# A change to a kernel

A Trainium2 kernel in Tile for eight cores. Each change is traced through the code before it is run; then its result is given, and at the end why.

## The inputs

From the reference program:

~~~python
D_MODEL = 1024
BATCH = 1
SEQ = 256
DEPTH = 1
GDN_HEADS = 8
GDN_DK = 128
GDN_DV = 128
GDN_CONV = 4
GDN_CHUNK = 64
NSA_HEADS = 8
NSA_GROUPS = 2
NSA_DH = 128
CMP_BLOCK = 32
CMP_STRIDE = 16
CMP_HIDDEN = 256
SEL_BLOCK = 64
SEL_TOPN = 16
WINDOW = 512
NSA_Q_BLOCK = 32
FORCE_BONUS = 1000.0
REL_BUCKETS = 32
REL_MAX_DIST = 1024
FFN_HIDDEN = ((8 * D_MODEL + 3 * 256 - 1) // (3 * 256)) * 256
NORM_EPS = 1e-6
GDN_QK_W = GDN_HEADS * GDN_DK
GDN_V_W = GDN_HEADS * GDN_DV
NSA_W = NSA_HEADS * NSA_DH
NSA_KV_W = NSA_GROUPS * NSA_DH
IN_SPLITS = (GDN_QK_W, GDN_QK_W, GDN_V_W, GDN_V_W, GDN_HEADS, GDN_HEADS,
             NSA_W, 6 * NSA_KV_W, 3 * NSA_HEADS, 2 * D_MODEL)
IN_WIDTH = sum(IN_SPLITS)
kernel_name = "hybrid_gdn_nsa_gated_merge_swiglu"
_drawn_inputs = setup_float32
def setup_float32(seed: int = 0) -> dict:
    key = jax.random.key(0)
    ks = jax.random.split(key, 21)
    L = DEPTH
    f32 = jnp.float32
    def nrm(k, shape, scale):
        return jax.random.normal(k, shape, f32) * scale
    dt = jnp.exp(jax.random.uniform(ks[5], (L, GDN_HEADS), f32, math.log(1e-3), math.log(1e-1)))
    return {
        "x": nrm(ks[0], (BATCH, SEQ, D_MODEL), 1.0),
        "norm1_w": 1.0 + nrm(ks[1], (L, D_MODEL), 0.02),
        "w_in": nrm(ks[2], (L, D_MODEL, IN_WIDTH), D_MODEL ** -0.5),
        "conv_w": nrm(ks[3], (L, GDN_CONV, 2 * GDN_QK_W + GDN_V_W), GDN_CONV ** -0.5),
        "a_log": jnp.log(jax.random.uniform(ks[4], (L, GDN_HEADS), f32, 1.0, 16.0)),
        "dt_bias": dt + jnp.log(-jnp.expm1(-dt)),
        "gdn_norm_w": 1.0 + nrm(ks[6], (L, GDN_DV), 0.02),
        "cmp_pe": nrm(ks[7], (L, 2, CMP_BLOCK, NSA_DH), 0.02),
        "cmp_w1": nrm(ks[8], (L, 2, CMP_BLOCK * NSA_DH, CMP_HIDDEN), (CMP_BLOCK * NSA_DH) ** -0.5),
        "cmp_w2": nrm(ks[9], (L, 2, CMP_HIDDEN, NSA_DH), CMP_HIDDEN ** -0.5),
        "q_norm_w": 1.0 + nrm(ks[10], (L, NSA_DH), 0.02),
        "k_norm_w": 1.0 + nrm(ks[11], (L, 3, NSA_DH), 0.02),
        "rel_bias": nrm(ks[12], (REL_BUCKETS, NSA_HEADS), 0.5),
        "w_proj_a": nrm(ks[13], (L, GDN_V_W, D_MODEL), GDN_V_W ** -0.5),
        "w_proj_b": nrm(ks[14], (L, NSA_W, D_MODEL), NSA_W ** -0.5),
        "w_out": nrm(ks[15], (L, D_MODEL, D_MODEL), D_MODEL ** -0.5),
        "norm2_w": 1.0 + nrm(ks[16], (L, D_MODEL), 0.02),
        "w_gate": nrm(ks[17], (L, D_MODEL, FFN_HIDDEN), D_MODEL ** -0.5),
        "w_up": nrm(ks[18], (L, D_MODEL, FFN_HIDDEN), D_MODEL ** -0.5),
        "w_down": nrm(ks[19], (L, FFN_HIDDEN, D_MODEL), FFN_HIDDEN ** -0.5),
    }
def setup_float32(seed=0):
    import zlib
    import numpy as np
    out = dict(_drawn_inputs(seed))
    spreads = {}
    factors = {'norm1_w': 4.28,
     'gdn_norm_w': 8.0,
     'cmp_pe': 43.521,
     'q_norm_w': 8.0,
     'k_norm_w': 8.0,
     'norm2_w': 13.517,
     'rel_bias': 4.98}
    for name, (base, spread) in spreads.items():
        noise = np.random.default_rng([zlib.crc32(name.encode()), seed]).standard_normal(out[name].shape)
        drawn = base * np.exp(spread * noise) if base else spread * noise
        out[name] = jnp.asarray(drawn.astype(out[name].dtype))
    for name, factor in factors.items():
        out[name] = (out[name] * factor).astype(out[name].dtype)
    return out
def setup_inputs():
    return {k: jnp.asarray(v).astype(jnp.bfloat16) for k, v in setup_float32(0).items()}
~~~

## The kernel

This version passes the check below. Parts that the changes do not touch are left out, as marked.

~~~python
import numpy as np
import ml_dtypes
import concourse.bass as bass
import concourse.tile as tile
from concourse import mybir
AF = mybir.ActivationFunctionType
OP = mybir.AluOpType
AX = mybir.AxisListType
F32 = mybir.dt.float32
BF = mybir.dt.bfloat16
NEG = -1e30
EPS = 1e-6
GROUPS = [list(range(8))]
BUCKET_EDGES = [16, 21, 27, 35, 46, 59, 77, 99, 128, 166, 216]
def input_shard_spec():
    ax = ("core_a", "core_b", "hbm")
    return {
        "a_log": (None, ax),
        "dt_bias": (None, ax),
        "rel_bias": (None, ax),
        "norm2_w": (None, ax),
        "cmp_pe": (None, "core_b", "hbm", None),
# ... lines 23 to 30 left out
class _InOrder:
    def __init__(self, tc, eng):
        self._tc, self._eng, self._last = tc, eng, None
    def pin(self, ins):
        if self._last is not None:
            self._tc.add_manual_dep(
                ins,
                self._last.name,
                mybir.DependencyInfo(mybir.DependencyClass.NoSync, mybir.DependencyReason.DATA),
                reason="program order",
            )
        self._last = ins
# ... lines 43 to 45 left out
            def index():
                block = self._tc.nc.cur_bb.bb.instructions
                seen = len(block)
                r = f()
                for ins in list(block)[seen:]:
                    self.pin(ins)
                return r
            return index
        def call(*a, **k):
            r = f(*a, **k)
            if r is not None and hasattr(r, "ins"):
                self.pin(r.ins)
            return r
        return call
def _consts():
# ... lines 61 to 66 left out
    def blk(n):
        return (i[:, None] // n) == (i[None] // n)
    m8 = blk(8)
    m32 = blk(32) & ~blk(8)
    m128 = ~blk(32)
    valid = np.zeros((128, 2))
    valid[:, 0] = i >= 31
    valid[:, 1] = 1
    mlo8 = np.where(m8 & (i[:, None] > i[None]), 0.0, NEG)
    big = np.concatenate([anti, upper, mask_lo, mask_up, mlo8, m32, m128, valid], 1)
    dist = 255 - np.arange(512)
    d = np.maximum(dist, 0)
# ... lines 79 to 82 left out
def kernel(tc, ins, outs):
    nc = tc.nc
    V, S, T, G, SY = (_InOrder(tc, e) for e in (nc.vector, nc.scalar, nc.tensor, nc.gpsimd, nc.sync))
# ... lines 86 to 93 left out
    ):
        def t_(shape, dt, name):
            return sb.tile(shape, dt, name=name)
        def pg(name, dt=F32, n=512):
            return ps.tile([128, n], dt, name=name, tag="g", bufs=4)
        def pn(name, dt=F32, n=512):
            return ps.tile([128, n], dt, name=name, tag="n", bufs=4)
        def send(cc, dst, src, recv, mode, pattern, sizes):
            inc = cc.remote_dma_broadcast_einops(dst, src, remote_sem=recv, sizes=sizes, **{mode: pattern})
            trig = next(i for i in reversed(nc.cur_bb.bb.instructions) if "RemoteDMABroadcast" in type(i).__name__ or "Broadcast" in type(i).__name__)
            G.pin(trig)
            return inc
        def exchange(name, dst, src, mode="repeat", pattern="R p f -> S p R f", sizes=None):
            with tc.collective(replica_groups=GROUPS, shared_outs=[dst], sems=1, stream=name) as cc:
                (recv,) = cc.sems
                inc = send(cc, dst, src, recv, mode, pattern, sizes)
                cc.wait_inc(recv, inc, acquire=[dst])
        def exchange2(name, pairs, pattern, sizes):
            dsts = [d for d, _ in pairs]
            with tc.collective(replica_groups=GROUPS, shared_outs=dsts, sems=1, stream=name) as cc:
                (recv,) = cc.sems
                inc = sum(send(cc, d, p, recv, "repeat", pattern, sizes) for d, p in pairs)
                cc.wait_inc(recv, inc, acquire=dsts)
        AGP = ("repeat", "R (q k) f -> S (R q) k f", {"k": 8})
# ... lines 118 to 139 left out
        gdram = nc.dram_tensor("gdram", [1, 512], BF)
        grow = t_([1, 512], BF, "grow")
        c1src = ins["cmp_w1"][0, 0].rearrange("(r p) c -> p r c", p=128)
        def wload(tile_ap, off, n=128):
            SY.dma_start(out=tile_ap, in_=w_in[0, :, bass.ds(off, n)].rearrange("(k p) c -> p k c", p=128))
        SY.dma_start(out=x[0][:], in_=ins["x"][0, 0:128, :])
        S.dma_start(out=x[1][:], in_=ins["x"][0, 128:256, :])
        S.dma_start(out=ident[:], in_=id_d[:])
        spid = SY.partition_id()
        S.dma_start(out=va[:], in_=ins["norm1_w"][:, :].rearrange("o (k p) -> (o k) p", p=128))
        S.preload_act_table_set("natural_log_exp_and_others")
        G.dma_start(out=hp2[:, 0:1], in_=ins["a_log"][:, :].to_broadcast([128, 1]))
        G.dma_start(out=hp2[:, 1:2], in_=ins["dt_bias"][:, :].to_broadcast([128, 1]))
# ... lines 153 to 155 left out
        SY.dma_start(
            out=vc_[:],
            in_=ins["conv_w"][0].rearrange("t (s c) -> t s c", s=3)[:, :, bass.ds(spid * 128, 128)],
        )
        SY.dma_start(out=cb[:], in_=big_d[:])
# ... lines 161 to 178 left out
        def loads_b():
            SY.dma_start(out=gdram[:, :], in_=grow[:])
            SY.dma_start(out=hk[:], in_=bass.AP(gdram[:, :].tensor, 0, [[1, 128], [1, 384]]))
        wz = t_([128, 512], BF, "wz")
        V.memset(wz[:], 0.0)
# ... lines 184 to 190 left out
        tpid = T.partition_id()
        gpid = G.partition_id()
        pads = []
        for nm_ in "kqv":
# ... lines 195 to 205 left out
        m128 = cb[:, 768:896]
        valid = cb[:, 896:898]
        def rsqrt(out_ap, in_ap, n):
            G.tensor_tensor(out=out_ap, in0=in_ap, in1=mhalf[0:in_ap.shape[0], 0:n], op=OP.pow)
        def warm(n):
            wp = pg("warm")
            for _ in range(n):
                T.matmul(wp[:], lhsT=wz[:, 0:128], rhs=wz[:], start=True, stop=True)
# ... lines 214 to 226 left out
        def xsl(k):
            b, i = slot[k]
            return xps[b][:, i * 256:(i + 1) * 256]
# ... lines 230 to 234 left out
        vx = t_([128, 2], F32, "vx")
        V.tensor_scalar(vx[:], ssx[:], 1.0 / 1024, EPS, OP.mult, OP.add)
        rsqrt(rstd[:], vx[:], 2)
        G.dma_start(out=vb[4:5, :], in_=ins["k_norm_w"][0, bass.ds((gpid % 4) // 2 + 1, 1), :])
        for k in (4, 5, 6):
            S.activation(hT[:, k, :], xsl(k), AF.Copy, scale=n1T[:, k:k + 1])
        for k in (0, 1, 2, 3):
            V.tensor_scalar(hT[:, k, :], xsl(k), n1T[:, k:k + 1], None, OP.mult)
# ... lines 243 to 252 left out
        for r in range(4, 8):
            S.activation(cdg[:, r, :], ident[:], AF.Copy, scale=cwT[:, r:r + 1])
        for r in range(0, 4):
            G.tensor_scalar(cdg[:, r, :], ident[:], cwT[:, r:r + 1], None, OP.mult)
# ... lines 257 to 260 left out
        for r in range(8, 12):
            G.tensor_scalar(cdg[:, r, :], ident[:], cwT[:, r:r + 1], None, OP.mult)
        G.tensor_copy(hTh[:], hT[:, :, bass.ds(gpid % 2 * 128, 128)])
        G.tensor_copy(rstdh[:], rstd[:, bass.ds(gpid % 2, 1)])
        xs = t_([128, 2, 128], BF, "xs")
        def proj(w, part=None, pp=None):
            pp = pn("pp") if pp is None else pp
            ks = korder if part is None else korder[4 * part:4 * part + 4]
            for k in ks:
                T.matmul(pp[:, 0:256], lhsT=w[:, k, :], rhs=hT[:, k, :], start=(k == korder[0]), stop=(k == korder[-1]))
            return pp if part == 0 else pp[:, 0:256]
# ... lines 272 to 282 left out
        za = t_([128, 2], F32, "za")
        V.tensor_scalar(za[:], abf[:, :, bass.ds(vpid, 1)].rearrange("p a o -> p (a o)"), hp2[:, 1:2], None, OP.add)
        nab = t_([128, 2], F32, "nab")
        V.scalar_tensor_tensor(nab[:], za[:], -1.0, za[:], OP.mult, OP.min)
# ... lines 287 to 298 left out
        def conv(pad, tap0):
            cp = pg("cp")
            for i in range(4):
                T.matmul(cp[:, 0:256], lhsT=cdg[:, tap0 + i, :], rhs=pad[:, i:i + 256], start=(i == 0), stop=(i == 3))
            return cp[:, 0:256]
        def silu2(cp, out_ap, nm):
            th = wk.tile([128, 256], F32, name="th" + nm, tag="th", bufs=3)
            S.activation(th[:], cp, AF.Tanh, scale=0.5)
            V.scalar_tensor_tensor(out_ap, th[:], 1.0, cp, OP.add, OP.mult)
        cpk = conv(pads[0], 4)
        ppq = proj(wq_, 1, ppq)
        sp = t_([128, 2], F32, "sp")
        V.scalar_tensor_tensor(sp[:], za[:], 0.0, lz[:], OP.max, OP.add)
        gd = t_([128, 2], F32, "gd")
        V.tensor_scalar(gd[:], sp[:], nega[:, 0:1], None, OP.mult)
# ... lines 314 to 316 left out
        gsel = t_([128, 2, 4], F32, "gsel")
        V.tensor_copy(gsel[:, :, 0:1], abf[:, :, bass.ds(vpid + 8, 1)])
        V.tensor_copy(gsel[:, :, 1:4], abf[:, :, bass.ds(vpid * 3 + 24, 3)])
        silu2(cpk, kqT[:, 0, :], "k")
        sqkq = t_([128, 2, 256], BF, "sqkq")
# ... lines 322 to 329 left out
        def masked(m):
            return m.unsqueeze(1).to_broadcast([128, 2, 128])
        dlo8 = t_([128, 2, 128], F32, "dlo8")
        V.tensor_tensor(dlo8[:], rwv, masked(mlo8), OP.add)
        V.tensor_tensor(pads[1][:, 3:259], ppq, rbc[:], OP.mult)
        kkp = pn("kkp")
# ... lines 336 to 341 left out
        sgt = t_([128, 2, 4], F32, "sgt")
        S.activation(sgt[:], gsel[:], AF.Tanh, scale=0.5)
        ppv = proj(wv_, None, pg("ppv"))
        cpq = conv(pads[1], 0)
        dlo = t_([128, 2, 128], F32, "dlo")
        dup = t_([128, 2, 128], F32, "dup")
        sg = t_([128, 2, 4], F32, "sg")
        ssk = t_([128, 2], F32, "ssk")
        rks = t_([128, 2], F32, "rks")
# ... lines 351 to 353 left out
        for c in range(2):
            S.activation(dlo8[:, c, :], dlo8[:, c, :], AF.Exp, bias=gc[:, c:c + 1])
        V.tensor_scalar(sg[:], sgt[:], 0.5, 0.5, OP.mult, OP.add)
        sgv = t_([128, 2], F32, "sgv")
        V.tensor_scalar(ssk[:], ssp[:, 0:2], 4 * EPS, None, OP.add)
        V.reciprocal(rks[:], ssk[:])
        V.tensor_tensor(arow[:], sg[:, :, 0], rks[:], OP.mult)
        rsqrt(rk[:], ssk[:], 2)
        Am = t_([128, 2, 128], BF, "Am")
# ... lines 363 to 365 left out
        NT = t_([128, 2, 128], BF, "NT")
# ... lines 367 to 369 left out
        thq = wk.tile([128, 256], F32, name="thq", tag="th", bufs=3)
        S.activation(thq[:], cpq, AF.Tanh, scale=0.5)
        for c in range(2):
            V.scalar_tensor_tensor(A8[:, c, :], kkv[:, c, 0, :], arow[:, c:c + 1], dlo8[:, c, :], OP.mult, OP.mult)
# ... lines 374 to 387 left out
        eq = t_([128, 2], F32, "eq")
        vec = t_([128, 21], F32, "vec")
        gw2 = t_([128, 1], F32, "gw2")
        zs = t_([128, 2, 128], F32, "zs")
        wpa = t_([128, 8, 128], BF, "wpa")
# ... lines 393 to 397 left out
        def gate(ap):
            G.memset(ap, 0.0)
        def loads_kv():
            gate(wmg[0:1, 0, 0, 0:1])
            wload(wmg[:, :, 0, :], spid * 128 + 6696)
        def loads_cmp():
            gate(wmg[0:1, 0, 1, 0:1])
            wload(wmg[:, :, 1, :], spid * 128 + 7720)
            SY.dma_start(out=wpb[:], in_=ins["w_proj_b"][0].rearrange("(p k) c -> p k c", k=8))
            SY.dma_start(out=wpa[:], in_=ins["w_proj_a"][0].rearrange("(p k) c -> p k c", k=8))
            SY.dma_start(out=wot[:], in_=ins["w_out"][0].rearrange("(p k) c -> p k c", k=8))
            SY.dma_start(out=wfg[:], in_=ins["w_gate"][0].rearrange("(k p) c -> p k c", p=128))
            SY.dma_start(out=wfu[:], in_=ins["w_up"][0].rearrange("(k p) c -> p k c", p=128))
            loads_down(0)
        def loads_down(m):
            mm = 128 if m < 2 else 96
            wd = ins["w_down"][0].rearrange("(r h) c -> h r c", h=352)
            if m > 0:
                gate(wfd[0:1, m, 0, 0:1])
            SY.dma_start(out=wfd[0:mm, m, :, :], in_=wd[m * 128:m * 128 + mm, :, :])
# ... lines 418 to 422 left out
        def ftile(n=128):
            ft[0] += 1
            return wk.tile([128, n], BF, name=f"f{ft[0]}", tag=f"f{n}", bufs=14)
        def cp_(c, out_ap, in_ap, scale=None):
            if c == 0:
                if scale is None:
                    V.tensor_copy(out_ap, in_ap)
                else:
                    V.tensor_scalar(out_ap, in_ap, scale, None, OP.mult)
            elif scale is None:
                S.copy(out_ap, in_ap)
            else:
                S.activation(out_ap, in_ap, AF.Copy, scale=scale)
        def gdn():
            N = [A8[:, c, :] for c in range(2)]
# ... lines 438 to 474 left out
            for c in range(2):
# ... lines 476 to 482 left out
                if c == 0:
                    G.tensor_tensor(brk[:], sg[:, :, 0], rk[:], OP.mult)
                    G.tensor_scalar(hbrk[:], brk[:], 0.5, None, OP.mult)
                yield
# ... lines 487 to 498 left out
            for c in range(2):
# ... lines 500 to 507 left out
                if c == 1:
                    tkp = pg("tkp", BF, 1024)
                    T.transpose(tkp[:, 0:128], kqT[:, 0, 0:128], ident[:])
                    for c in range(2):
                        T.transpose(tkp[:, (1 + c) * 128:(2 + c) * 128], v2T[:, c * 128:(c + 1) * 128], ident[:])
                    S.activation(rv[:, 0, :], tkp[:, 128:256], AF.Copy, scale=hbrk[:, 0:1])
                    S.activation(rv[:, 1, :], tkp[:, 256:384], AF.Copy, scale=hbrk[:, 1:2])
                    S.activation(kdec[:], tkp[:, 0:128], AF.Copy, scale=ekd[:, 0:1])
                yield
            p = pg("r7")
            xt = X2[0][:, 128:256]
            T.matmul(p[:, 0:128], lhsT=xt, rhs=A128[:, 0, :], start=True, stop=True)
            T.matmul(p[:, 128:256], lhsT=A128[:, 0, :], rhs=xt, start=True, stop=True)
            n0 = ftile(256)
            u0 = ftile(128)
            V.tensor_scalar(n0[:], p[:, 0:256], -1.0, None, OP.mult)
            pu = pg("r7u")
            T.matmul(pu[:, 0:128], lhsT=xt, rhs=rv[:, 0, :], start=True, stop=True)
            S.copy(u0[:], pu[:, 0:128])
            yield
            p1 = pg("r7b")
            xt1 = X2[1][:, 128:256]
            T.matmul(p1[:, 0:128], lhsT=xt1, rhs=A128[:, 1, :], start=True, stop=True)
            T.matmul(p1[:, 128:256], lhsT=A128[:, 1, :], rhs=xt1, start=True, stop=True)
            n1 = ftile(256)
            S.activation(n1[:], p1[:, 0:256], AF.Copy, scale=-1.0)
            yield
            p = pg("r8")
            T.matmul(p[:, 128:256], lhsT=n0[:, 0:128], rhs=n0[:, 128:256], start=True, stop=True)
            T.matmul(p[:, 0:128], lhsT=ident[:], rhs=u0[:], start=True, stop=False)
            T.matmul(p[:, 0:128], lhsT=n0[:, 128:256], rhs=u0[:], start=False, stop=True)
            w0 = ftile(256)
            V.tensor_copy(w0[:], p[:, 0:256])
            yield
            p1 = pg("r8b")
            T.matmul(p1[:, 256:384], lhsT=n1[:, 0:128], rhs=n1[:, 128:256], start=True, stop=True)
            T.matmul(p1[:, 0:256], lhsT=ident[:], rhs=X2[1][:], start=True, stop=False)
            T.matmul(p1[:, 0:128], lhsT=n1[:, 128:256], rhs=X2[1][:, 0:128], start=False, stop=False)
            T.matmul(p1[:, 128:256], lhsT=X2[1][:, 0:128], rhs=n1[:, 128:256], start=False, stop=True)
            yx = ftile(384)
            S.copy(yx[:], p1[:, 0:384])
            yield
            vn = t_([128, 2, 128], BF, "vn")
            p = pg("r9")
            T.matmul(p[:, 0:128], lhsT=ident[:], rhs=w0[:, 0:128], start=True, stop=False)
            T.matmul(p[:, 0:128], lhsT=w0[:, 128:256], rhs=w0[:, 0:128], start=False, stop=True)
            V.tensor_copy(vn[:, 0, :], p[:, 0:128])
            yield
            p1 = pg("r9b")
            T.matmul(p1[:, 0:128], lhsT=ident[:], rhs=yx[:, 128:256], start=True, stop=False)
            T.matmul(p1[:, 0:128], lhsT=yx[:, 0:128], rhs=yx[:, 256:384], start=False, stop=True)
            xt1 = ftile(128)
            S.copy(xt1[:], p1[:, 0:128])
            yield
            stp = pg("stp")
            T.matmul(stp[:, 0:128], lhsT=kdec[:], rhs=vn[:, 0, :], start=True, stop=True)
            st = t_([128, 128], BF, "st")
            V.tensor_copy(st[:], stp[:, 0:128])
            otp = pg("otp")
            T.matmul(otp[:, 0:128], lhsT=Pm[:, 0, :], rhs=vn[:, 0, :], start=True, stop=True)
            o0 = t_([128, 128], F32, "o0")
            S.copy(o0[:], otp[:, 0:128])
            yield
            sso = t_([128, 2], F32, "sso")
            vo = t_([128, 2], F32, "vo")
            ro = t_([128, 2], F32, "ro")
            qse = t_([128, 128], F32, "qse")
            def norm_out(c, o):
                j2 = wk.tile([128, 128], BF, name="junko", tag="junko")
                S.activation(j2[:], o, AF.Square, accum_out=sso[:, c:c + 1])
                G.tensor_scalar(vo[:, c:c + 1], sso[:, c:c + 1], 1.0 / 128, eq[:, c:c + 1], OP.mult, OP.add)
                rsqrt(ro[:, c:c + 1], vo[:, c:c + 1], 1)
            def finish_out(os):
                yv = [ftile(128) for _ in range(2)]
                for c in range(2):
                    V.scalar_tensor_tensor(yv[c][:], os[c][:], ro[:, c:c + 1], zs[:, c, :], OP.mult, OP.mult)
                for c in range(2):
                    ytp = pg("ytp", BF, 1024)
                    T.transpose(ytp[:, 0:128], yv[c][:], ident[:])
                    V.tensor_scalar(ya[c][:], ytp[:, 0:128], gw2[:, 0:1], None, OP.mult)
            ksp = pg("ksp")
            T.matmul(ksp[:, 0:128], lhsT=kqT[:, 0, 128:256], rhs=st[:], start=True, stop=True)
            w1 = t_([128, 128], BF, "w1")
            V.scalar_tensor_tensor(w1[:], ksp[:, 0:128], nsc1[:, 0:1], rv[:, 1, :], OP.mult, OP.add)
            qsp = pg("qsp")
            T.matmul(qsp[:, 0:128], lhsT=kqT[:, 1, 128:256], rhs=st[:], start=True, stop=True)
            yield
            S.activation(qse[:], qsp[:, 0:128], AF.Copy, scale=egc[:, 1:2])
            yield
            v1p = pg("v1p")
            T.matmul(v1p[:, 0:128], lhsT=xt1[:], rhs=w1[:], start=True, stop=True)
            V.tensor_copy(vn[:, 1, :], v1p[:, 0:128])
            yield
            o1p = pg("o1p")
            T.matmul(o1p[:, 0:128], lhsT=Pm[:, 1, :], rhs=vn[:, 1, :], start=True, stop=True)
            o1 = t_([128, 128], F32, "o1")
            V.tensor_tensor(o1[:], o1p[:, 0:128], qse[:], OP.add)
            yield
            norm_out(0, o0[:])
            norm_out(1, o1[:])
            yield
            finish_out((o0, o1))
            yield
        pT = t_([128, 8, 128], BF, "pT")
        mgp = []
        sgm = t_([128, 2, 256], F32, "sgm")
        def mgates2(b_):
            mr = wk.tile([128, 256], F32, name="mr", tag="mr")
            V.tensor_tensor(mr[:], mgp[b_][:, 0:256], rbc[:], OP.mult)
            mt = wk.tile([128, 256], F32, name="mt", tag="mt")
            S.activation(mt[:], mr[:], AF.Tanh, scale=0.5)
            G.tensor_scalar(sgm[:, b_, :], mt[:], 0.5, 0.5, OP.mult, OP.add)
        def nsa():
            kvp = pn("kvp")
            def kvmm(ks):
                for k in ks:
                    T.matmul(kvp[:, 0:256], lhsT=hTh[:, k, :], rhs=wkv[:, k, :, :].rearrange("p a c -> p (a c)"), start=(k == 0), stop=(k == 7))
            kvmm(range(2))
            V.tensor_tensor(pads[2][:, 3:259], ppv, rbc[:], OP.mult)
            V.tensor_tensor(dlo[:], rwv, masked(mlo), OP.add)
            yield
            kvmm(range(2, 8))
            ssn = t_([128, 1], F32, "ssn")
            j3 = wk.tile([128, 128], BF, name="junkk", tag="junko")
            S.activation(j3[:], kvp[:, 0:128], AF.Square, scale=rstdh[:, 0:1], accum_out=ssn[:])
            yield
            vk = t_([128, 1], F32, "vk")
            V.tensor_scalar(vk[:], ssn[:], 1.0 / 128, EPS, OP.mult, OP.add)
            V.scalar_tensor_tensor(dup[:], rwv, -1.0, masked(mup), OP.mult, OP.add)
            rkn = t_([128, 1], F32, "rkn")
            rsqrt(rkn[:], vk[:], 1)
            crp = proj(wcr, 0)
            for c in range(2):
                S.activation(dlo[:, c, :], dlo[:, c, :], AF.Exp, bias=gc[:, c:c + 1])
            for c in range(2):
                S.activation(dup[:, c, :], dup[:, c, :], AF.Exp, bias=ngc[:, c:c + 1])
            yield
            crp = proj(wcr, 1, crp)
            for c in range(2):
                V.scalar_tensor_tensor(Am[:, c, :], kkv[:, c, 0, :], arow[:, c:c + 1], dlo[:, c, :], OP.mult, OP.mult)
                G.tensor_tensor(A32[:, c, :], Am[:, c, :], m32, OP.mult)
            yield
            vbt = pn("vbt", BF, 1024)
            T.transpose(vbt[:, 0:21], vb[:], ident[0:21, 0:21])
            V.tensor_copy(vec[:], vbt[:, 0:21])
            kn = t_([128, 128], BF, "kn")
            V.tensor_scalar(kn[:], kvp[:, 0:128], rkn[:, 0:1], rstdh[:, 0:1], OP.mult, OP.mult)
            pay1 = t_([128, 256], BF, "pay1")
            S.activation(pay1[:, 128:256], kvp[:, 128:256], AF.Copy, scale=rstdh[:, 0:1])
            yield
            qp = pn("qp")
            def tokmm(p, w, a, ks):
                for k in ks:
                    T.matmul(p[:, a * 128:(a + 1) * 128], lhsT=hT[:, k, a * 128:(a + 1) * 128], rhs=w[:, k, :], start=(k == 0), stop=(k == 7))
            tokmm(qp, wnq, 0, range(8))
            craw = t_([128, 256], F32, "craw")
            V.tensor_tensor(craw[:], crp, rbc[:], OP.mult)
            knp = pn("knp", BF, 1024)
            T.transpose(knp[:, 0:128], kn[:], ident[:])
            yield
            tokmm(qp, wnq, 1, range(8))
            rpe = t_([128, 16, 16], BF, "rpe")
            V.tensor_tensor(rpe[:], craw[:].rearrange("p (n r) -> p r n", r=16), vec[:, 5:21].unsqueeze(2).to_broadcast([128, 16, 16]), OP.add)
            S.activation(pay1[:, 0:128], knp[:, 0:128], AF.Copy, scale=vec[:, 4:5])
            ev1 = t_([128, 8, 256], BF, "ev1")
            exchange("kv", ev1[:], pay1[:])
            loads_kv()
            ssqn = t_([128, 2], F32, "ssqn")
            for a_ in range(2):
                j4 = wk.tile([128, 128], BF, name="junkq", tag="junko")
                S.activation(j4[:], qp[:, a_ * 128:(a_ + 1) * 128], AF.Square, scale=rstd[:, a_:a_ + 1], accum_out=ssqn[:, a_:a_ + 1])
            yield
            cpv = conv(pads[2], 8)
            V.scalar_tensor_tensor(kqT[:, 1, :], thq[:], 1.0, cpq, OP.add, OP.mult)
            vq = t_([128, 2], F32, "vq")
            V.tensor_scalar(vq[:], ssqn[:], 1.0 / 128, EPS, OP.mult, OP.add)
            rq = t_([128, 2], F32, "rq")
            rsqrt(rq[:], vq[:], 2)
            yield
            cmpp = pn("cmpp")
            for j in range(2):
                for r in range(16):
                    T.matmul(cmpp[:, j * 16:(j + 1) * 16], lhsT=cw1[r // 8][:, r % 8, j * 128:(j + 1) * 128], rhs=rpe[:, r, :], start=(r == 0), stop=(r == 15))
            thv = wk.tile([128, 256], F32, name="thv", tag="th", bufs=3)
            S.activation(thv[:], cpv, AF.Tanh, scale=0.5)
            V.scalar_tensor_tensor(v2T[:], thv[:], 1.0, cpv, OP.add, OP.mult)
            sq_ = t_([128, 2], F32, "sq_")
            V.scalar_tensor_tensor(sq_[:], rq[:], 128 ** -0.5, rstd[:], OP.mult, OP.mult)
            yield
            pay2 = t_([128, 32], F32, "pay2")
            V.tensor_copy(pay2[:], cmpp[:, 0:32])
            ev2 = t_([128, 8, 32], F32, "ev2")
            exchange("cmp", ev2[:], pay2[:])
            loads_cmp()
            S.activation(ekd[:], gc[:, 0:1], AF.Exp, bias=gc[:, 2:3], scale=-1.0)
            S.activation(egc[:], gc[:, 0:2], AF.Exp)
            yield
            qn = t_([128, 2, 128], BF, "qn")
            for a in range(2):
                V.tensor_scalar(qn[:, a, :], qp[:, a * 128:(a + 1) * 128], sq_[:, a:a + 1], None, OP.mult)
            qtp = pn("qtp", BF, 1024)
            for a in range(2):
                T.transpose(qtp[:, a * 128:(a + 1) * 128], qn[:, a, :], ident[:])
            yield
            qT = t_([128, 256], BF, "qT")
            V.tensor_scalar(qT[:], qtp[:, 0:256], vec[:, 2:3], None, OP.mult)
            G.tensor_tensor(sqkq[:, 1, :], kqT[:, 1, :], kqT[:, 1, :], OP.mult)
            hid = t_([128, 2, 2, 15], F32, "hid")
            v4 = gpid // 4 * 4
            for v_ in range(2):
                h0 = ev2[:, bass.ds(v4 + 2 * v_, 1), :].rearrange("p o (j n) -> p (o j) n", n=16)
                h1 = ev2[:, bass.ds(v4 + 2 * v_ + 1, 1), :].rearrange("p o (j n) -> p (o j) n", n=16)
                G.tensor_tensor(hid[:, v_, :, :], h0[:, :, 0:15], h1[:, :, 1:16], OP.add)
            G.tensor_tensor(sgv[:], sg[:, :, 1], valid, OP.mult)
            G.tensor_scalar(gw2[:], vec[:, 0:1], 0.5, None, OP.mult)
            for a in range(2):
                G.tensor_copy(xs[:, a, :], x[a][:, bass.ds(gpid * 128, 128)])
            for c in range(2):
                T.matmul(kkv[:, c, 1, :], lhsT=kqT[:, 0, c * 128:(c + 1) * 128], rhs=kqT[:, 1, c * 128:(c + 1) * 128], start=True, stop=True)
            yield
            ssq_ = pn("ssq_")
            for c in range(2):
                T.matmul(ssq_[:, c:1 + c], lhsT=sqkq[:, 1, c * 128:(c + 1) * 128], rhs=ones1[:], start=True, stop=True)
            V.tensor_scalar(eq[:], ssq_[:, 0:2], 4 * EPS, EPS * 128, OP.add, OP.mult)
            V.scalar_tensor_tensor(nsc1[:], arow[:, 1:2], -1.0, egc[:, 1:2], OP.mult, OP.mult)
            yield
            t4 = tpid // 4 * 4
            def ev(w, half, kv):
                return ev1[:, bass.ds(t4 + 2 * w + half, 1), kv * 128:(kv + 1) * 128].rearrange("p o c -> p (o c)")
            l0 = pn("l0")
            for w in range(2):
                o = l0[:, w * 128:(w + 1) * 128]
                T.matmul(o, lhsT=anti, rhs=hk[:, 128:256], start=True, stop=False)
                T.matmul(o, lhsT=qT[:, 0:128], rhs=ev(w, 0, 0), start=False, stop=True)
            nm = t_([128, 2, 3], F32, "nm")
            V.tensor_reduce(out=nm[:, 0, 1:3], in_=l0[:, 0:256].rearrange("p (w s) -> p w s", w=2), axis=AX.X, op=OP.max, negate=True)
            thh = t_([128, 2, 2, 15], F32, "thh")
            S.activation(thh[:], hid[:], AF.Tanh, scale=0.5)
            hs = t_([128, 2, 2, 15], BF, "hs")
            V.scalar_tensor_tensor(hs[:].rearrange("p a b c -> p (a b c)"), thh[:].rearrange("p a b c -> p (a b c)"), 1.0, hid[:].rearrange("p a b c -> p (a b c)"), OP.add, OP.mult)
            V.tensor_tensor(Pm[:, 0, :], kkv[:, 0, 1, :], dup[:, 0, :], OP.mult)
            sums = t_([128, 2, 3], F32, "sums")
            pr0 = t_([128, 2, 128], BF, "pr0")
            pr1 = t_([128, 2, 256], BF, "pr1")
            prc = t_([128, 2, 15], BF, "prc")
            yield
            l1 = pn("l1")
            def l1mm(w):
                T.matmul(l1[:, w * 256:(w + 1) * 256], lhsT=anti, rhs=hk[:, 0:256], start=True, stop=False)
                for half in range(2):
                    T.matmul(l1[:, w * 256 + half * 128:w * 256 + (half + 1) * 128], lhsT=qT[:, 128:256], rhs=ev(w, half, 0), start=False, stop=(half == 1))
            def exp0(w):
                S.activation(pr0[:, w, :], l0[:, w * 128:(w + 1) * 128], AF.Exp, bias=nm[:, 0, 1 + w:2 + w], accum_out=sums[:, 0, 1 + w:2 + w])
            l1mm(0)
            kcp = pn("kcp")
            for v_ in range(2):
                for j in range(2):
                    T.matmul(kcp[0:15, v_ * 128:(v_ + 1) * 128], lhsT=hs[:, v_, j, :], rhs=cw2[:, v_, j, :], start=(j == 0), stop=(j == 1))
            l1mm(1)
            exp0(0)
            ssc = t_([15, 1], F32, "ssc")
            j5 = wk.tile([128, 128], BF, name="junkc", tag="junko")
            S.activation(j5[0:15, :], kcp[0:15, 0:128], AF.Square, scale=0.5, accum_out=ssc[:])
            exp0(1)
            vcn = t_([15, 1], F32, "vcn")
            V.tensor_scalar(vcn[:], ssc[:], 1.0 / 128, EPS, OP.mult, OP.add)
            rc = t_([15, 1], F32, "rc")
            rsqrt(rc[:], vcn[:], 1)
            V.tensor_reduce(out=nm[:, 1, 1:3], in_=l1[:, 0:512].rearrange("p (w s) -> p w s", w=2), axis=AX.X, op=OP.max, negate=True)
            V.tensor_tensor(Pm[:, 1, :], kkv[:, 1, 1, :], dup[:, 1, :], OP.mult)
            yield
            kcn = t_([15, 128], BF, "kcn")
            V.tensor_scalar(kcn[:], kcp[0:15, 0:128], rc[:, 0:1], 0.5, OP.mult, OP.mult)
            for w in range(2):
                S.activation(pr1[:, w, :], l1[:, w * 256:(w + 1) * 256], AF.Exp, bias=nm[:, 1, 1 + w:2 + w], accum_out=sums[:, 1, 1 + w:2 + w])
            vc = t_([15, 128], BF, "vc")
            S.activation(vc[:], kcp[0:15, 128:256], AF.Copy, scale=0.5)
            rsm = t_([128, 2, 3], F32, "rsm")
            cf = t_([128, 2, 3], F32, "cf")
            V.reciprocal(rsm[:, 0, 1:3], sums[:, 0, 1:3])
            V.tensor_tensor(cf[:, 0, 1:3], rsm[:, 0, 1:3], sg[:, 0, 2:4], OP.mult)
            for w in range(2):
                G.tensor_scalar(pr0[:, w, :], pr0[:, w, :], cf[:, 0, 1 + w:2 + w], None, OP.mult)
            yield
            kctp = pn("kctp", BF, 1024)
            T.transpose(kctp[:, 0:15], kcn[:], ident[0:15, 0:15])
            kcT = t_([128, 15], BF, "kcT")
            V.tensor_scalar(kcT[:], kctp[:, 0:15], vec[:, 3:4], None, OP.mult)
            yield
            lc = pn("lc")
            for a in range(2):
                o = lc[:, 16 * a:15 + 16 * a]
                b0 = 159 if a == 0 else 31
                T.matmul(o, lhsT=anti, rhs=hk[:, b0:b0 + 225:16], start=True, stop=False)
                T.matmul(o, lhsT=qT[:, a * 128:(a + 1) * 128], rhs=kcT[:], start=False, stop=True)
            zp = pn("zp")
            tokmm(zp, wgz, 0, range(8))
            V.tensor_reduce(out=nm[:, :, 0], in_=lc[:, 0:32].rearrange("p (w s) -> p w s", w=2)[:, :, 0:15], axis=AX.X, op=OP.max, negate=True)
            for a in range(2):
                S.activation(prc[:, a, :], lc[:, 16 * a:15 + 16 * a], AF.Exp, bias=nm[:, a, 0:1], accum_out=sums[:, a, 0:1])
            V.reciprocal(rsm[:, 1, 1:3], sums[:, 1, 1:3])
            V.tensor_tensor(cf[:, 1, 1:3], rsm[:, 1, 1:3], sg[:, 1, 2:4], OP.mult)
            for w in range(2):
                V.tensor_scalar(pr1[:, w, :], pr1[:, w, :], cf[:, 1, 1 + w:2 + w], None, OP.mult)
            yield
            ptp = pn("ptp", BF, 1024)
            for w in range(2):
                T.transpose(ptp[:, w * 128:(w + 1) * 128], pr0[:, w, :], ident[:])
            ptp2 = pn("ptp2", BF, 1024)
            for w in range(2):
                for s2 in range(2):
                    T.transpose(ptp2[:, (2 * w + s2) * 128:(2 * w + s2 + 1) * 128], pr1[:, w, s2 * 128:(s2 + 1) * 128], ident[:])
            tokmm(zp, wgz, 1, range(8))
            V.reciprocal(rsm[:, :, 0], sums[:, :, 0])
            V.tensor_tensor(cf[:, :, 0], rsm[:, :, 0], sgv[:], OP.mult)
            V.tensor_tensor(prc[:], prc[:], cf[:, :, 0:1].to_broadcast([128, 2, 15]), OP.mult)
            zr = t_([128, 2, 128], F32, "zr")
            thz = t_([128, 2, 128], F32, "thz")
            V.tensor_tensor(zr[:], zp[:, 0:256].rearrange("p (a c) -> p a c", a=2), rstd[:].unsqueeze(2).to_broadcast([128, 2, 128]), OP.mult)
            S.copy(pT[:, 0:2, :].rearrange("p a b -> p (a b)"), ptp[:, 0:256])
            S.activation(thz[:], zr[:], AF.Tanh, scale=0.5)
            yield
            S.copy(pT[:, 2:6, :].rearrange("p a b -> p (a b)"), ptp2[:, 0:512])
            V.scalar_tensor_tensor(zs[:].rearrange("p a c -> p (a c)"), thz[:].rearrange("p a c -> p (a c)"), 1.0, zr[:].rearrange("p a c -> p (a c)"), OP.add, OP.mult)
            yield
            ptc = pn("ptc", BF, 1024)
            for a in range(2):
                T.transpose(ptc[0:15, a * 128:(a + 1) * 128], prc[:, a, :], ident[:])
            V.tensor_copy(pT[0:15, 6:8, :].rearrange("p a b -> p (a b)"), ptc[0:15, 0:256])
            yield
            ybp = [pn("ybp") for _ in range(2)]
            for t in range(2):
                for w in range(2):
                    for s2 in range(1 + t):
                        T.matmul(ybp[t][:, 0:128], lhsT=ev(w, s2, 1), rhs=pT[:, 2 * t + (1 + t) * w + s2, :], start=(w == 0 and s2 == 0), stop=False)
            for t in range(2):
                T.matmul(ybp[t][:, 0:128], lhsT=vc[:], rhs=pT[0:15, 6 + t, :], start=False, stop=True)
            for t in range(2):
                S.copy(yb[:, t, :], ybp[t][:, 0:128])
            yield
        def gates():
            for b_ in range(2):
                mp = pg("mp")
                mgp.append(mp)
                for k in range(8):
                    T.matmul(mp[:, 0:256], lhsT=wmg[:, k, b_, :], rhs=hT[:, k, :], start=(k == 0), stop=(k == 7))
                    if k % 2 == 1:
                        yield
        steps = {"n": nsa(), "g": gdn(), "m": gates()}
        for step in "ng" * 8 + "gn" * 5 + "ngggg" + "ngmg" + "ngnggm" + "ngmgnm" + "nmnmnmg":
            next(steps[step], None)
        for c in range(2):
            exchange2(f"y{c}", [(evb[c][:], yb[:, c, :]), (eva[c][:], ya[c][:])], AGP[1], AGP[2])
        loads_down(2)
        for gen in steps.values():
            for _ in gen:
                pass
        for b_ in range(2):
            mgates2(b_)
        S.preload_act_table_set("silu_and_others")
        mx = [t_([128, 128], BF, f"mx{c}") for c in range(2)]
        evm = [t_([128, 8, 128], BF, f"evm{c}") for c in range(2)]
        h2 = [t_([128, 128], BF, f"h2{c}") for c in range(2)]
        evh = [t_([128, 8, 128], BF, f"evh{c}") for c in range(2)]
        x2b = [t_([128, 128], BF, f"x2b{c}") for c in range(2)]
        pay5 = [t_([128, 1], F32, f"pay5{c}") for c in range(2)]
        ev5 = [t_([128, 8, 1], F32, f"ev5{c}") for c in range(2)]
        r2 = [t_([128, 1], F32, f"r2{c}") for c in range(2)]
        act = [t_([128, 3, 128], BF, f"act{c}") for c in range(2)]
        eact = [[t_([128, 8, 128], BF, f"eact{c}{m}") for m in range(3)] for c in range(2)]
        x2t = [t_([128, 128], F32, f"x2t{c}") for c in range(2)]
        ob = [t_([128, 128], BF, f"ob{c}") for c in range(2)]
        evo = [t_([128, 8, 128], BF, f"evo{c}") for c in range(2)]
        tmb = [t_([128, 128], F32, f"tmb{c}") for c in range(2)]
        def mstage(t, b_):
            mp = pn("mstage")
            wt, ev = ((wpa, eva), (wpb, evb))[b_]
            for k in range(8):
                T.matmul(mp[:, 0:128], lhsT=wt[:, k, :], rhs=ev[t][:, k, :], start=(k == 0), stop=(k == 7))
            if b_ == 1:
                V.tensor_tensor(tmb[t][:], mp[:, 0:128], sgm[:, 1, t * 128:(t + 1) * 128], OP.mult)
                return
            tm = wk.tile([128, 128], F32, name="tm", tag="tm")
            V.tensor_tensor(tm[:], mp[:, 0:128], sgm[:, 0, t * 128:(t + 1) * 128], OP.mult)
            V.tensor_tensor(mx[t][:], tm[:], tmb[t][:], OP.add)
            exchange(f"mx{t}", evm[t][:], mx[t][:], *AGP)
        sq2 = [t_([128, 128], BF, f"sq2{c}") for c in range(2)]
        def xstage(t):
            xp_ = pg("x2p")
            T.matmul(xp_[:, 0:128], lhsT=xs[:, t, :], rhs=ident[:], start=True, stop=False)
            for k in range(8):
                T.matmul(xp_[:, 0:128], lhsT=wot[:, k, :], rhs=evm[t][:, k, :], start=False, stop=(k == 7))
            V.tensor_scalar(h2[t][:], xp_[:, 0:128], vec[:, 1:2], None, OP.mult)
            exchange(f"h2{t}", evh[t][:], h2[t][:])
            S.activation(sq2[t][:], xp_[:, 0:128], AF.Square)
            V.tensor_copy(x2b[t][:], xp_[:, 0:128])
        def sstage(t):
            sp_ = pn("sstage")
            T.matmul(sp_[:, 0:1], lhsT=sq2[t][:], rhs=ones1[:], start=True, stop=True)
            V.tensor_copy(pay5[t][:], sp_[:, 0:1])
            exchange(f"s2{t}", ev5[t][:], pay5[t][:])
        def tstage(t):
            xt_ = pg("x2tp")
            T.matmul(xt_[:, 0:128], lhsT=x2b[t][:], rhs=ident[:], start=True, stop=True)
            S.copy(x2t[t][:], xt_[:, 0:128])
        def rstage(t):
            s2t = wk.tile([128, 1], F32, name="s2t", tag="s2t")
            V.tensor_reduce(out=s2t[:], in_=ev5[t][:].rearrange("p r a -> p a r"), axis=AX.X, op=OP.add)
            v2_ = wk.tile([128, 1], F32, name="v2_", tag="v2_")
            V.tensor_scalar(v2_[:], s2t[:], 1.0 / 1024, EPS, OP.mult, OP.add)
            rsqrt(r2[t][:], v2_[:], 1)
        def fmm(t, m):
            mm = 128 if m < 2 else 96
            fp = pn("fp")
            for u, wt in enumerate((wfg, wfu)):
                for k in range(8):
                    T.matmul(fp[:, u * 128:u * 128 + mm], lhsT=evh[t][:, k, :], rhs=wt[:, k, m * 128:m * 128 + mm], start=(k == 0), stop=(k == 7))
            return fp
        def fact(t, m, fp):
            mm = 128 if m < 2 else 96
            sl = wk.tile([128, 128], F32, name="sl", tag="sl")
            S.activation(sl[:, 0:mm], fp[:, 0:mm], AF.Silu, scale=r2[t][:, 0:1])
            am = wk.tile([128, 128], BF, name="am", tag="am")
            V.tensor_tensor(am[:, 0:mm], sl[:, 0:mm], fp[:, 128:128 + mm], OP.mult)
            return am
        def fsend(t, m, am):
            mm = 128 if m < 2 else 96
            tp = pg("tp", BF, 1024)
            T.transpose(tp[0:mm, 0:128], am[:, 0:mm], ident[:])
            V.tensor_copy(act[t][0:mm, m, :], tp[0:mm, 0:128])
            exchange(f"act{t}{m}", eact[t][m][0:mm], act[t][0:mm, m, :])
        fo = [None, None]
        def dstage(t, m):
            mm = 128 if m < 2 else 96
            if m == 0:
                fo[t] = pg("fo")
            for r in range(8):
                T.matmul(fo[t][:, 0:128], lhsT=eact[t][m][0:mm, r, :], rhs=wfd[0:mm, m, r, :], start=(m == 0 and r == 0), stop=(m == 2 and r == 7))
        def ostage(t):
            V.scalar_tensor_tensor(ob[t][:], fo[t][:, 0:128], r2[t][:, 0:1], x2t[t][:], OP.mult, OP.add)
            exchange(f"out{t}", evo[t][:], ob[t][:])
            SY.dma_start(out=outs[0][0, t * 128:(t + 1) * 128, :], in_=evo[t][:].rearrange("p r c -> p (r c)"))
        warm(3)
        for t in range(2):
            for b_ in (1, 0):
                mstage(t, b_)
        warm(5)
        xstage(0)
        sstage(0)
        xstage(1)
        warm(2)
        loads_down(1)
        f00 = fmm(0, 0)
        rstage(0)
        sstage(1)
        f01 = fmm(0, 1)
        a00 = fact(0, 0, f00)
        fsend(0, 0, a00)
        rstage(1)
        f02 = fmm(0, 2)
        a01 = fact(0, 1, f01)
        fsend(0, 1, a01)
        f10 = fmm(1, 0)
        a02 = fact(0, 2, f02)
        fsend(0, 2, a02)
        f11 = fmm(1, 1)
        a10 = fact(1, 0, f10)
        fsend(1, 0, a10)
        f12 = fmm(1, 2)
        a11 = fact(1, 1, f11)
        fsend(1, 1, a11)
        dstage(0, 0)
        a12 = fact(1, 2, f12)
        fsend(1, 2, a12)
        tstage(0)
        tstage(1)
        dstage(0, 1)
        dstage(0, 2)
        ostage(0)
        dstage(1, 0)
        dstage(1, 1)
        dstage(1, 2)
        ostage(1)
~~~

## The check

Each version is built for the chip and then run in the instruction-level simulator with its race detector on. The run must end, and the outputs must be finite and agree with the reference within bounds. A version can fail by a data race, a semaphore race, a deadlock, NaN or inf, wrong values, a read of memory that it has not written, or a refusal by the build. The simulator fills memory that was never written with NaN and refuses most reads of bytes that still belong to an earlier tile. Tile gives a tile its slot at its first write; tiles of one tag take their slots in the order in which the code first writes them, while other ready work may be reordered; a deadlock over slots is found when the kernel is built.

## Change 1, to the kernel above

~~~diff
--- before.py
+++ after.py
@@ -712,16 +712,16 @@
             qT = t_([128, 256], BF, "qT")
             V.tensor_scalar(qT[:], qtp[:, 0:256], vec[:, 2:3], None, OP.mult)
             G.tensor_tensor(sqkq[:, 1, :], kqT[:, 1, :], kqT[:, 1, :], OP.mult)
+            G.tensor_tensor(sgv[:], sg[:, :, 1], valid, OP.mult)
+            G.tensor_scalar(gw2[:], vec[:, 0:1], 0.5, None, OP.mult)
+            for a in range(2):
+                G.tensor_copy(xs[:, a, :], x[a][:, bass.ds(gpid * 128, 128)])
             hid = t_([128, 2, 2, 15], F32, "hid")
             v4 = gpid // 4 * 4
             for v_ in range(2):
                 h0 = ev2[:, bass.ds(v4 + 2 * v_, 1), :].rearrange("p o (j n) -> p (o j) n", n=16)
                 h1 = ev2[:, bass.ds(v4 + 2 * v_ + 1, 1), :].rearrange("p o (j n) -> p (o j) n", n=16)
                 G.tensor_tensor(hid[:, v_, :, :], h0[:, :, 0:15], h1[:, :, 1:16], OP.add)
-            G.tensor_tensor(sgv[:], sg[:, :, 1], valid, OP.mult)
-            G.tensor_scalar(gw2[:], vec[:, 0:1], 0.5, None, OP.mult)
-            for a in range(2):
-                G.tensor_copy(xs[:, a, :], x[a][:, bass.ds(gpid * 128, 128)])
             for c in range(2):
                 T.matmul(kkv[:, c, 1, :], lhsT=kqT[:, 0, c * 128:(c + 1) * 128], rhs=kqT[:, 1, c * 128:(c + 1) * 128], start=True, stop=True)
             yield
@@ -741,10 +741,6 @@
                 T.matmul(o, lhsT=qT[:, 0:128], rhs=ev(w, 0, 0), start=False, stop=True)
             nm = t_([128, 2, 3], F32, "nm")
             V.tensor_reduce(out=nm[:, 0, 1:3], in_=l0[:, 0:256].rearrange("p (w s) -> p w s", w=2), axis=AX.X, op=OP.max, negate=True)
-            thh = t_([128, 2, 2, 15], F32, "thh")
-            S.activation(thh[:], hid[:], AF.Tanh, scale=0.5)
-            hs = t_([128, 2, 2, 15], BF, "hs")
-            V.scalar_tensor_tensor(hs[:].rearrange("p a b c -> p (a b c)"), thh[:].rearrange("p a b c -> p (a b c)"), 1.0, hid[:].rearrange("p a b c -> p (a b c)"), OP.add, OP.mult)
             V.tensor_tensor(Pm[:, 0, :], kkv[:, 0, 1, :], dup[:, 0, :], OP.mult)
             sums = t_([128, 2, 3], F32, "sums")
             pr0 = t_([128, 2, 128], BF, "pr0")
@@ -758,6 +754,10 @@
                     T.matmul(l1[:, w * 256 + half * 128:w * 256 + (half + 1) * 128], lhsT=qT[:, 128:256], rhs=ev(w, half, 0), start=False, stop=(half == 1))
             def exp0(w):
                 S.activation(pr0[:, w, :], l0[:, w * 128:(w + 1) * 128], AF.Exp, bias=nm[:, 0, 1 + w:2 + w], accum_out=sums[:, 0, 1 + w:2 + w])
+            thh = t_([128, 2, 2, 15], F32, "thh")
+            S.activation(thh[:], hid[:], AF.Tanh, scale=0.5)
+            hs = t_([128, 2, 2, 15], BF, "hs")
+            V.scalar_tensor_tensor(hs[:].rearrange("p a b c -> p (a b c)"), thh[:].rearrange("p a b c -> p (a b c)"), 1.0, hid[:].rearrange("p a b c -> p (a b c)"), OP.add, OP.mult)
             l1mm(0)
             kcp = pn("kcp")
             for v_ in range(2):
@@ -854,7 +854,7 @@
                     if k % 2 == 1:
                         yield
         steps = {"n": nsa(), "g": gdn(), "m": gates()}
-        for step in "ng" * 8 + "gn" * 5 + "ngggg" + "ngmg" + "ngnggm" + "ngmgnm" + "nmnmnmg":
+        for step in "ng" * 8 + "gngnggngngng" + "ngg" + "ngmg" + "ngnggm" + "ngmgnm" + "nmnmnmg":
             next(steps[step], None)
         for c in range(2):
             exchange2(f"y{c}", [(evb[c][:], yb[:, c, :]), (eva[c][:], ya[c][:])], AGP[1], AGP[2])
~~~

### Trace

1. Hunks in order.
   - Hunk 1 (twelfth nsa segment): the GpSimd lines writing `sgv`, `gw2` and `xs` move ahead of the two `hid` adds that read `ev2`.
   - Hunk 2: `thh` and `hs` leave the l0 segment.
   - Hunk 3: the same four lines land in the l1 segment, before `l1mm(0)`. Shapes, [128,2,2,15], are unchanged.
   - Hunk 4: `"gn" * 5 + "ngggg"` becomes `"gngnggngngng" + "ngg"`. This changes the trace order of gdn and nsa segments, which touches PSUM tags g and n.

2. Counts in the schedule. The old piece has 5+4 = 9 g and 5+1 = 6 n. The new piece has 7+2 = 9 g and 5+1 = 6 n. After either, g stands at 17 and n at 14, so the tail runs the same segments. nsa has 22 yields and the string gives 8+6+1+2+2+3 = 22 n, so `yb` still precedes `exchange2`.

3. Which gdn segments move? Part of gdn is left out, so its printed end is the anchor. The schedule gives 8+9+2+3+2+1 = 25 g. `finish_out` reads `zs`, written in n20, and g24 precedes n20; `ya` must exist before `exchange2`. In the passing code `finish_out` is therefore g25. Counting yields back: norm 24, o1p 23, v1p 22, qse 21, ksp 20, stp 19, r9b 18, r9 17, r8b 16, r8 15, r7b 14, r7 13, tkp 12.

4. Orders written out.
   - Old: g9 n9 g10 n10 g11 n11 g12 n12 g13 n13 n14 g14 g15 g16 g17.
   - New: g9 n9 g10 n10 g11 g12 n11 g13 n12 g14 n13 g15 n14 g16 g17.
   - Only g12 to g15 gain on nsa; g9 to g11 keep their places exactly.

5. Does g12 read anything from n11, now traced after it? Its printed reads are `kqT[:, 0, ...]`, `v2T`, `hbrk` and `ekd`. `v2T` is written in n9 and `ekd` in n10 (`S.activation(ekd[:], gc[:, 0:1], ...)`); `hbrk` comes from an earlier gdn segment. n11 writes only `qn` and `qtp`. Lines at the head of that loop body are left out; every printed operand is ready.

6. g13 to g15 use `X2`, `A128`, `rv`, `ident` and the tiles `n0`, `u0`, `n1`, `w0`. g13 moves ahead of n12, g14 ahead of n13, and g15 ahead of n14. Those nsa segments write `qT`, `sqkq`, `sgv`, `gw2`, `xs`, `hid`, `kkv`, `ssq_`, `eq`, `nsc1`, `l0`, `nm` and `Pm[:, 0, :]`. The consumers of `nsc1` (g20), `Pm` (g19, g23) and `eq` (g24) are still later than n13, n14 and n15. No name is read before its write.

7. Can the tag g rotation jam? The last nsa tile of tag g in this stretch is `cpv`, first written in n8 and last read in n9. From there to the first `mp`, in the segment after g18, the printed tag g tiles belong to gdn alone, whose own order is fixed. So the sequence tkp, r7, r7u, r7b, r8 and on is unchanged, and each is evacuated in its own segment.

8. Tag n, four slots: `kkp` stays live through `kkv` until `Pm[:, 1, :]` in n15. The nsa order qtp, ssq_, l0, l1, kcp is the same. At kcp the live set is kkp, l0, l1, kcp, which is four; `ssq_` was freed by the `eq` read in n13. Moving `hs` ahead of l1 adds no tag n tile. `kctp` takes a slot in n17, after the `kkv` read.

9. Is `hs` ready for kcp? Its new lines stand before `l1mm(0)`, and kcp's `lhsT=hs[:, v_, j, :]` comes later in that segment. `hid` was written in n12. On Scalar the Tanh precedes both `exp0` calls, and their bias `nm[:, 0, ...]` is from n14. `thh` has no reader besides `hs`, and `hs` none besides kcp, so leaving n14 strands nothing.

10. GpSimd reorder: `sgv` reads `sg` and `valid`, `gw2` reads `vec` (n5), `xs` reads the loaded `x`. None needs `ev2`. The collective wait `cc.wait_inc(recv, inc, acquire=[dst])` was traced in n10 and still precedes the `hid` adds. No trigger is traced between n10 and the y exchanges, so a peer waits for nothing extra. The operands are SBUF only, as the PSUM page's ban on GpSimd access demands.

11. Could cross-queue waits form a cycle? Each pinned queue follows one trace order, and each new data wait points back along it: hid to thh to hs to kcp, ekd to kdec, v2T to tkp. The Trainium skill's VectorE page warns that program order alone does not make a same-engine read safe; these are tile accesses whose semaphores Tile generates, including the `thh` edge from Scalar to Vector.

12. Weighing: no missing write, changed count or longer slot lifetime turned up. The riskiest new access is g12 reading `ekd` ahead of n11; the line writing `ekd` in n10 closes it, since the new string places n10 before g12. The forecast is a pass, with the left-out gdn lines as the remaining doubt.

Verdict before the run: it passes the check (chance of passing: 94 in 100).

### Result

The version passed the check.

## Why change 1 passed

A near version read memory that it had not written, or went out of bounds:

~~~text
concourse.bass_interp.WorkerFailure: Worker process crashed during simulation: 1 (exit code 1), 3 (exit code 1), 5 (exit code 1), 6 (exit code 1), 8 (exit code 1)
Worker 1 raised RuntimeError: Attempt to read data for sbuf tensor yb_422 (id: 107) accessed memory that's uninitialized
(The other workers' errors are in this exception's `raised`, and on stderr.)
~~~

From that version to this one:

~~~diff
--- before.py
+++ after.py
@@ -855,5 +855,5 @@
                         yield
         steps = {"n": nsa(), "g": gdn(), "m": gates()}
-        for step in "ng" * 8 + "gngnggngngngg" + "gngmg" + "ngnggm" + "ngmgnm" + "nmnmnmg":
+        for step in "ng" * 8 + "gngnggngngng" + "ngg" + "ngmg" + "ngnggm" + "ngmgnm" + "nmnmnmg":
             next(steps[step], None)
         for c in range(2):
~~~

The schedule string is where this could most easily have broken. `nsa()` has 22 yields, and `yb` is written by `S.copy(yb[:, t, :], ybp[t][:, 0:128])` before the last of them. `exchange2(f"y{c}", ...)` sends `yb` right after the loop, so "n" must occur at least 22 times.

The new string has 8 + 5 + 1 + 1 + 2 + 2 + 3 = 22 n and 25 g.

The near version's `"gngnggngngngg" + "gngmg"` gives 8 + 5 + 1 + 2 + 2 + 3 = 21 n and also 25 g. There the segment that writes `yb` ran only in the drain loop `for gen in steps.values():`, after the sends had been traced. Its message, `sbuf tensor yb_422 ... uninitialized`, names that tile. The deciding rule comes from the code: a generator advances one segment per letter, and the send reads `yb` as traced so far.

The moves inside the segments hold too. `hid` is traced in the twelfth nsa segment; `thh` and `hs` come in the fifteenth, ahead of the `kcp` matmuls that read `hs`. The only nsa products that the printed part of gdn's twelfth segment reads early are `v2T` and `ekd`, from the ninth and tenth nsa segments, both traced before it.

The trace in hindsight. The forecast was right. Step 2 decided it: it counted 22 n against 22 yields and tied that to `yb` preceding `exchange2`, which is the very count the near version misses by one. 

The gdn numbering in step 3 was inferred by counting back from the printed end, because earlier gdn lines are left out; a recount of the printed segments agrees. Step 8 rests on left-out lines for `kkv` being a view of `kkp`, and step 11 on the partly left-out pinning class. The pass settles the doubt over the left-out gdn lines in the simulator only; a chip run is not run.

To carry over. When a schedule string that advances generators is rewritten, recount each letter against the yields needed before the first consumer traced after the loop, then check each segment that moved ahead of another for operands the other writes.
